# A change to a kernel

A Trainium2 kernel in Tile. Each change is traced through the code before it is run; then its result is given, and at the end why.

## The inputs

From the reference program:

~~~python
D_MODEL = 2048
BATCH = 1
SEQ = 256
DEPTH = 1
SSM_WIDTH = D_MODEL // 2
SSM_GROUP = 16
SSM_GROUPS = SSM_WIDTH // SSM_GROUP
SSM_STATE = 64
DT_MIN = 0.001
DT_MAX = 0.1
ATTN_HEADS = 8
HEAD_DIM = 128
ATTN_WIDTH = ATTN_HEADS * HEAD_DIM
MOBA_BLOCK = 256
MOBA_TOPK = 3
Q_BLOCK = 128
REL_BUCKETS = 32
REL_MAX_DIST = 128
D_FF = 4 * D_MODEL
N_MOD = 6
EPS = 1e-6
NEG_INF = -1e30
IN_WIDTH = SSM_WIDTH + 3 * ATTN_WIDTH + 2 * D_MODEL
kernel_name = "hybrid_s5_moba_gated_block"
_drawn_inputs = setup_inputs
def setup_inputs(seed: int = 0) -> dict:
    key = jax.random.key(seed)
    ks = jax.random.split(key, 24)
    f32 = jnp.float32
    nrm = lambda k, shape, s: jax.random.normal(k, shape, f32) * s
    n_idx = jnp.arange(SSM_STATE, dtype=f32)
    a_re = -0.5 + nrm(ks[4], (DEPTH, SSM_GROUPS, SSM_STATE), 0.01)
    a_im = math.pi * n_idx + nrm(ks[5], (DEPTH, SSM_GROUPS, SSM_STATE), 0.01)
    log_dt = jax.random.uniform(ks[6], (DEPTH, SSM_GROUPS), f32,
                                math.log(DT_MIN), math.log(DT_MAX))
    return {
        "x": nrm(ks[0], (BATCH, SEQ, D_MODEL), 1.0),
        "c": nrm(ks[1], (BATCH, D_MODEL), 1.0),
        "rel_bias": nrm(ks[2], (REL_BUCKETS, ATTN_HEADS), 0.5),
        "w_ada": nrm(ks[3], (DEPTH, D_MODEL, N_MOD * D_MODEL), 0.5 * D_MODEL ** -0.5),
        "b_ada": nrm(ks[7], (DEPTH, N_MOD * D_MODEL), 0.02),
        "norm_mix_g": 1.0 + nrm(ks[8], (DEPTH, D_MODEL), 0.02),
        "w_in": nrm(ks[9], (DEPTH, D_MODEL, IN_WIDTH), D_MODEL ** -0.5),
        "ssm_a_re": a_re,
        "ssm_a_im": a_im,
        "ssm_log_dt": log_dt,
        "ssm_b_re": nrm(ks[10], (DEPTH, SSM_GROUPS, SSM_STATE, SSM_GROUP), (2 * SSM_GROUP) ** -0.5),
        "ssm_b_im": nrm(ks[11], (DEPTH, SSM_GROUPS, SSM_STATE, SSM_GROUP), (2 * SSM_GROUP) ** -0.5),
        "ssm_c_re": nrm(ks[12], (DEPTH, SSM_GROUPS, SSM_GROUP, SSM_STATE), (2 * SSM_STATE) ** -0.5),
        "ssm_c_im": nrm(ks[13], (DEPTH, SSM_GROUPS, SSM_GROUP, SSM_STATE), (2 * SSM_STATE) ** -0.5),
        "ssm_d": nrm(ks[14], (DEPTH, SSM_WIDTH), 1.0),
        "w_glu": nrm(ks[15], (DEPTH, SSM_WIDTH, SSM_WIDTH), SSM_WIDTH ** -0.5),
        "b_glu": nrm(ks[16], (DEPTH, SSM_WIDTH), 0.02),
        "w_proj_ssm": nrm(ks[17], (DEPTH, SSM_WIDTH, D_MODEL), SSM_WIDTH ** -0.5),
        "w_proj_attn": nrm(ks[18], (DEPTH, ATTN_WIDTH, D_MODEL), ATTN_WIDTH ** -0.5),
        "w_out": nrm(ks[19], (DEPTH, D_MODEL, D_MODEL), D_MODEL ** -0.5),
        "norm_mlp_g": 1.0 + nrm(ks[20], (DEPTH, D_MODEL), 0.02),
        "w_ff1": nrm(ks[21], (DEPTH, D_MODEL, D_FF), D_MODEL ** -0.5),
        "w_ff2": nrm(ks[22], (DEPTH, D_FF, D_MODEL), D_FF ** -0.5),
        "norm_final_g": 1.0 + nrm(ks[23], (D_MODEL,), 0.02),
    }
def setup_inputs(seed=0):
    import zlib
    import numpy as np
    out = dict(_drawn_inputs(seed))
    spreads = {}
    factors = {'rel_bias': 3.412,
     'norm_mix_g': 8.0,
     'ssm_a_re': 64.0,
     'ssm_a_im': 64.0,
     'ssm_log_dt': 64.0,
     'ssm_b_re': 64.0,
     'ssm_b_im': 64.0,
     'ssm_c_re': 64.0,
     'ssm_c_im': 64.0,
     'w_glu': 2.732,
     'b_glu': 64.0,
     'norm_mlp_g': 6.184,
     'norm_final_g': 8.323}
    for name, (base, spread) in spreads.items():
        noise = np.random.default_rng([zlib.crc32(name.encode()), seed]).standard_normal(out[name].shape)
        drawn = base * np.exp(spread * noise) if base else spread * noise
        out[name] = __import__('jax').numpy.asarray(drawn.astype(out[name].dtype))
    for name, factor in factors.items():
        out[name] = (out[name] * factor).astype(out[name].dtype)
    return out
~~~

## The kernel

This version passes the check below. Parts that the changes do not touch are left out, as marked.

~~~python
import math
from contextlib import ExitStack, nullcontext
import numpy as np
import concourse.bacc as bacc
import concourse.bass as bass
import concourse.tile as tile
from concourse import mybir
from concourse.bass_utils import run_bass_kernel_spmd as _run
from concourse.masks import make_identity
F32 = mybir.dt.float32
F32R = mybir.dt.float32r
I32 = mybir.dt.int32
AF = mybir.ActivationFunctionType
OP = mybir.AluOpType
AX = mybir.AxisListType
P = 128
S = 256
D = 2048
KT = D // P
DFF = 8192
H = 8
# ... lines 22 to 69 left out
class Kern:
    def __init__(self, ctx, tc, a, out):
        self.tc, self.nc, self.a, self.out = tc, tc.nc, a, out
        e = ctx.enter_context
        self.cp = e(tc.tile_pool(name="cp", bufs=1))
        self.big = e(tc.tile_pool(name="big", bufs=1))
        self.wp = e(tc.tile_pool(name="wp", bufs=3))
# ... lines 77 to 79 left out
        self.early = True
        self.last = self.gate = self.hgate = self.agate = None
        self.gates = []
        self.pend = []
        self.tno = 0
        self.turn = None
# ... lines 86 to 93 stand in the diff
        return self.tc.high_priority(offset=HOT)
    def bank(self, name):
        return self.ps.tile([P, 512], F32, name=name, tag="mm", bufs=5)
    def four(self, name):
        if self.spare:
            self.spare = False
            banks = [self.bank(f"{name}0")] + [self.aux(f"{name}{b}") for b in range(1, 4)]
            with self.tc.high_priority(offset=OFF):
                for o in banks[1:] if self.cover else ():
                    self.nc.tensor.matmul(o, self.ah[:, 0, 0:P], self.a2[:, 0], start=True, stop=True)
# ... lines 104 to 110 left out
    def aux(self, name):
        return self.ps.tile([P, 512], F32, name=name, tag="ax", bufs=3)
    def tmp(self, name):
        return self.bank(name) if self.early else self.aux(name)
    def slot(self, tag, shape, dt=F32, name=None):
        return self.big.tile(shape, dt, name=name or tag, tag=tag, bufs=1)
    def after(self, ins=None):
        return self.tc.issue_after(ins.ins) if ins else nullcontext()
    def pin(self, ins):
        return self.tc.keep_in_program_order(ins)
    def idle(self, n, gate=None):
        o = self.unread[:, 0:P]
        for _ in range(n):
            with self.after(gate):
                self.nc.tensor.matmul(o, self.ones, self.ones, start=True, stop=True)
    def lane(self, name, jobs, rate, credit=0.0):
        self.lanes[name] = [list(jobs), rate, credit]
# ... lines 128 to 139 left out
    def load(self, src, kt, c0):
        w = self.wp.tile([P, 1024], F32, name="wraw", tag="wraw", bufs=7)
        if isinstance(kt, list):
            rows = src[kt[0] * P:(kt[0] + 2) * P, c0:c0 + 512].rearrange("(k p) c -> p k c", p=P)
            self.last = self.nc.sync.dma_start(w.rearrange("p (k c) -> p k c", k=2), rows)
        else:
# ... lines 146 to 153 stand in the diff
        return s
    def stream(self, src, kts, c0, homes=()):
        homes = list(homes)
        kts, nxt = list(kts), None
        for i, kt in enumerate(kts):
            with self.tc.high_priority(offset=OFF):
                w = nxt if nxt is not None else self.load(src, kt, c0)
                nxt = None
                home = homes.pop(0) if homes else None
                if home:
                    hi, lo = home
                else:
                    hi = self.wp.tile([P, 1024], F32R, name="whi", tag="whi", bufs=4)
                    lo = self.wp.tile([P, 1024], F32R, name="wlo", tag="wlo", bufs=4)
                self.gate, self.hgate = self.gates.pop(0) if self.gates else (None, None)
                self.tno += 1
                if self.pend and self.pend[0][0] <= self.tno - 2:
                    self.gate = self.pend.pop(0)[1]
# ... lines 172 to 179 stand in the diff
            self.step()
    def prime(self, *args):
        gen = self.stream(*args)
        self.primed = (next(gen), gen)
    def flow(self, *args):
        if self.primed:
            first, gen = self.primed
            self.primed = None
            yield first
# ... lines 189 to 191 left out
    def seeded(self, banks, seed):
        for o, d in zip(banks, seed or ()):
            with self.tc.high_priority(offset=OFF), self.after(self.seedgate):
                self.nc.scalar.copy(*d(o))
# ... lines 196 to 200 left out
        for banks in gen:
# ... lines 202 to 205 left out
    def gemm_n(self, *args, **kw):
        return self.run(self.steps_n(*args, **kw))
    def steps_t(self, src, kts, c0, xh, xl, koff=0, mid={}, homes=(), seed=None):
        nc = self.nc
        banks = self.four("pt")
        full = self.seeded(banks, seed)
        n = len(kts)
        for i, (kt, hi, lo) in enumerate(self.flow(src, kts, c0, homes)):
# ... lines 214 to 230 left out
    def gemm_d(self, src, kts, c0, x2):
        nc = self.nc
        banks = self.four("pd")
        pairs = self.pairs(list(kts))
        n = len(pairs)
        for i, (ks, hi, lo) in enumerate(self.stream(src, pairs, c0)):
            last = i == n - 1
# ... lines 238 to 250 left out
    def steps_n(self, src, kts, c0, xh, xl, koff=0, tail=1, mid={}, homes=(), seed=None):
        nc = self.nc
        banks = self.four("pn")
# ... lines 254 to 283 left out
    def ada_first(self, j, kt, done, home=None, gate=None):
# ... lines 285 to 287 left out
        def load(i):
            if home is None:
                w = st[i] = self.wp.tile([P, 1024], F32, name="wraw", tag="wraw", bufs=7)
            else:
                w = st[i] = home[i]
            with self.after(self.last):
                ld = nc.sync.dma_start(w, self.a["wan"][j, kt, i])
            if self.early or home is not None:
                self.last = ld
        def total(i):
            w = st.pop(i).rearrange("p (k n) -> p k n", k=8)
            if i == 0:
                st["p"] = self.aux("adap")
            p = st["p"][:, 0:P]
            with self.after(self.ss_last if self.early else gate):
                for k in range(8):
# ... lines 304 to 316 stand in the diff
        return ([(lambda i=i: load(i), lambda i=i: total(i)) for i in range(2)], fold, lambda: st["last"])
    def ada_job(self, vec, k0, n, done, ring=None):
        nc, v = self.nc, self.nc.vector
        pc = self.cp.tile([P, 2 * n], F32, name="pc", tag=f"pc{n}", bufs=3)
        st = {}
        def load(i):
            w = st[i] = ring.pop(0) if ring else self.wp.tile([P, 1024], F32, name="wraw", tag="wraw", bufs=7)
            r0 = vec * D + (k0 + i // 2) * P
            with self.after(self.last):
                ld = nc.sync.dma_start(w, self.a["wat"][r0:r0 + P, (i % 2) * 1024:(i % 2 + 1) * 1024])
            if self.early:
                self.last = ld
        def total(i):
            w = st.pop(i)
            with self.after(self.agate or (None if self.early else self.done[-1][0])):
                v.scalar_tensor_tensor(w, w, 1.0, self.cb[:, (i % 2) * 1024:(i % 2 + 1) * 1024], op0=OP.mult,
# ... lines 333 to 338 left out
    def shift_job(self, row, wb):
        nc, v = self.nc, self.nc.vector
        st = {}
        def load(i):
            w = st[i] = self.wp.tile([P, 1024], F32, name="wraw", tag="wraw", bufs=7)
            with self.after(self.last):
                nc.sync.dma_start(w, self.a["w1t"][i])
# ... lines 346 to 353 left out
    def ada_wide(self, vec, k0, n, done, ring):
        nc, v = self.nc, self.nc.vector
        pc = self.cp.tile([P, n], F32, name="pw", tag=f"pw{n}", bufs=3)
        st = {}
        def load(i):
            w = st[i] = ring.pop(0)
            r0 = vec * D + (k0 + i) * P
            for h in range(2):
                with self.after(self.last):
                    self.wide_ld = nc.sync.dma_start(w[:, h * 1024:(h + 1) * 1024],
                                                     self.a["wat"][r0:r0 + P, h * 1024:(h + 1) * 1024])
# ... lines 365 to 380 left out
    def ringed(self, units, free):
# ... lines 382 to 384 left out
        def first(some):
            for i in some:
                loads[i]()
# ... lines 388 to 393 left out
        for ld, total in units:
# ... lines 395 to 400 left out
    def ada_bcast(self, cols, dst, gate=None):
        p = self.aux("adab")
        for i in range(4):
            with self.after(gate):
                self.nc.tensor.transpose(p[:, i * P:(i + 1) * P], cols[:, i:i + 1].to_broadcast([P, P]), self.ident)
        self.nc.scalar.copy(dst, p)
    def col(self, name, n):
        return self.cp.tile([P, n], F32, name=name, tag=name)
    def consts(self):
        nc, a = self.nc, self.a
        self.mpos = self.col("mpos", 1)
        nc.gpsimd.memset(self.mpos, MAGIC)
        self.half = self.col("half", 1)
        nc.gpsimd.memset(self.half, 0.5)
        self.mneg = self.col("mneg", 1)
        nc.gpsimd.memset(self.mneg, -MAGIC)
# ... lines 417 to 434 stand in the diff
        self.bada = [self.cols[:, 40 + 16 * i:56 + 16 * i] for i in range(6)]
    def load_x(self):
        self.x = self.slot("X16", [P, 2, D], name="x")
        def piece(t, c):
            with self.after(None if self.early else self.last):
                self.nc.sync.dma_start(self.x[:, t, c], self.a["x"][0, t * P:(t + 1) * P, c])
        return [lambda t=t, c=c: piece(t, slice(c, c + 1024)) for c in (0, 1024) for t in range(2)]
    def rstd(self, ss, n, name):
# ... lines 443 to 446 left out
        nc.vector.tensor_scalar(v, ss, 1.0 / D, EPS, op0=OP.mult, op1=OP.add)
        self.sq_last = nc.scalar.activation(s, v, AF.Sqrt)
        nc.vector.reciprocal(s, s)
        nc.vector.scalar_tensor_tensor(t, s, -0.5, s, op0=OP.mult, op1=OP.mult)
        nc.vector.tensor_mul(t, t, v)
        self.rs_last = nc.vector.scalar_tensor_tensor(s, t, 1.5, s, op0=OP.add, op1=OP.mult)
        return s
    def norm1(self):
        nc, v = self.nc, self.nc.vector
        x = self.x
        p = self.aux("ss")
        jk = self.slot("S1", [P, 4, 4, S], name="junk")
        for i in range(4):
            with self.after(None if i else self.silu):
                self.squared = nc.scalar.activation(jk[:, i], x[:, 4 * i:4 * i + 4, :], AF.Square)
            v.tensor_add(jk[:, i, 0:2], jk[:, i, 0:2], jk[:, i, 2:4])
# ... lines 463 to 469 stand in the diff
        v.tensor_scalar(w, p[:, 0:S], 1.0 / D, EPS, op0=OP.mult, op1=OP.add)
        self.root = self.nc.scalar.activation(s, w, AF.Abs_reciprocal_sqrt)
        v.scalar_tensor_tensor(u, s, -0.5, s, op0=OP.mult, op1=OP.mult)
        v.tensor_mul(u, u, w)
        v.scalar_tensor_tensor(s, u, 1.5, s, op0=OP.add, op1=OP.mult)
    def scale1(self, k0, gate=None, n=2):
        x = self.x[:, k0:k0 + n, :]
        with self.after(gate):
            return self.nc.vector.tensor_mul(x, x, self.R[:, None, :].to_broadcast([P, n, S]))
    def make_h1(self, k0, A, B, n=2):
        nc = self.nc
        h = self.big.tile([P, 2, S], F32, name="htmp", tag="htmp", bufs=1)
        for k in range(n):
            kt = k0 + k
            nc.scalar.activation(h[:, k, :], self.x[:, kt, :], AF.Identity, scale=A[:, kt:kt + 1],
                                 bias=B[:, kt:kt + 1])
# ... lines 486 to 488 left out
        self.tt = self.slot("T", [P, 2, 1024], name="tt")
# ... lines 490 to 513 left out
    def bias_load(self):
# ... lines 515 to 517 left out
        for g in range(4):
            src = bass.AP(tensor=s.tensor, offset=s.offset + (P - 1 - 32 * g) * H,
# ... lines 520 to 542 left out
    def ssm_params(self):
        nc, a, v = self.nc, self.a, self.nc.vector
        tmp = lambda i: self.tz0[:, 1024 + 32 * i:1056 + 32 * i]
# ... lines 546 to 575 left out
    def ssm_params2(self):
        nc, v = self.nc, self.nc.vector
        r, mag, em1, are, aim, tmp = self.scan_in
        sh, sn = tmp(10), tmp(11)
# ... lines 580 to 616 left out
        self.cmp = self.slot("S5", [P, 4, 32, 16], name="cmp")
# ... lines 618 to 624 left out
        self.cc = self.slot("QT", [P, 2, 32, 4, 16], name="cc")
# ... lines 626 to 652 left out
    def ssm_build1(self, part):
# ... lines 654 to 658 left out
        A1, A2 = [(self.Are[:, k], self.Aim[:, k]) for k in range(2)]
# ... lines 660 to 666 left out
    def ssm_build2(self, i, b):
        nc = self.nc
        self.VT = self.bp.rearrange("p i j s c -> p i j (s c)")
        p = self.aux("trv")
        for k in range(4):
            nc.tensor.transpose(p[:, k * P:(k + 1) * P],
                                self.bp[:, i, 8 * b + 2 * k:8 * b + 2 * k + 2].rearrange("p j s c -> p (j s c)"),
                                self.ident)
        pv = p.rearrange("q (k h n) -> q h k n", h=2, n=64)
        for g, h in ((0, 0), (1, 1), (0, 1), (1, 0)):
            nc.scalar.copy(self.VT[64 * h:64 * h + 64, i, 8 * b + g:8 * b + 8:2, :], pv[64 * g:64 * g + 64, h])
    def ssm_build3(self, part):
        c = self.cc
        A1, A2 = [(self.Are[:, k], self.Aim[:, k]) for k in range(2)]
        if part == 0:
            return self.cmul(c[:, 0, :, 1], c[:, 1, :, 1], *A1, c[:, 0, :, 0], c[:, 1, :, 0], neg=True)
        else:
# ... lines 684 to 721 stand in the diff
                + sum([self.parts(self.ssm_build3, i) for i in (0, 1)], [])
                + [lambda i=i, b=b: self.ssm_build2(i, b) for i in range(2) for b in range(4)] + self.ssm_build4())
    def pairs(self, kts):
        return [kts[i:i + 2] for i in range(0, len(kts), 2)]
    def make_h(self, x, kts, A, B, gate=None, to=None):
        nc = self.nc
        self.h_lo = []
        ah, al = to or (self.ah, self.al)
        for ks in self.pairs(kts):
            p = self.tmp("trh")
            for k, kt in enumerate(ks):
                for t in range(2):
                    with self.after(gate):
                        nc.tensor.transpose(p[:, k * S + t * P:k * S + (t + 1) * P],
                                            x[:, t, kt * P:(kt + 1) * P], self.ident)
# ... lines 737 to 745 left out
    def attn1(self, h):
# ... lines 747 to 753 left out
        v.scalar_tensor_tensor(s[:, 0:128], p[:, 0:128], scale, self.tz[:, 128:256, h], op0=OP.mult, op1=OP.add)
        v.scalar_tensor_tensor(s[:, 128:384], p[:, 128:384], scale, self.tz[:, :, h], op0=OP.mult, op1=OP.add)
        st = self.cp.tile([P, 6], F32, name="ast", tag="ast", bufs=2)
        v.reduce_max(st[:, 0:1], s[:, 0:128], axis=AX.X, negate=True)
        v.reduce_max(st[:, 1:2], s[:, 128:384], axis=AX.X, negate=True)
        nc.scalar.activation(s[:, 0:128], s[:, 0:128], AF.Exp, bias=st[:, 0:1], accum_out=st[:, 2:3])
        nc.scalar.activation(s[:, 128:384], s[:, 128:384], AF.Exp, bias=st[:, 1:2], accum_out=st[:, 3:4])
# ... lines 761 to 763 left out
    def attn2(self, h):
        nc = self.nc
        s, pT = self.asc[:, h % 2, 0:384], self.asc[:, h % 2, 384:768]
# ... lines 767 to 773 stand in the diff
        p3 = self.aux("pav")
        hs = slice(h * P, (h + 1) * P)
        nc.tensor.matmul(p3[:, 0:S], self.v[:, 0, hs], pT[:, 0:S], start=True, stop=True)
        nc.tensor.matmul(p3[:, P:S], self.v[:, 1, hs], pT[:, S:384], start=False, stop=True,
                         skip_group_check=True)
        nc.scalar.copy(self.yatt[:, h, :], p3[:, 0:S])
# ... lines 780 to 810 left out
    def ssm_table(self, b):
        nc, v = self.nc, self.nc.vector
# ... lines 813 to 819 stand in the diff
        nc.scalar.activation(cs, cs, AF.Abs)
        nc.scalar.activation(cs, cs, AF.Sin, scale=-2.0 * math.pi, bias=self.hpi)
        return cs, sn
    def ssm_in(self, b, tabs):
# ... lines 824 to 826 left out
        cs, sn = self.cur = tabs.pop(b)
        pr, pi = self.aux("vr"), self.aux("vi")
        for i, p in ((0, pr), (1, pi)):
            for k in range(8):
                c = slice(k * 64, (k + 1) * 64)
                for h in range(2):
                    q = slice(64 * h, 64 * h + 64)
# ... lines 834 to 843 left out
    def ssm_scan(self, b):
        v = self.nc.vector
        cs, sn = self.cur
# ... lines 847 to 852 left out
        hi = lambda z: f(z)[:, :, 1:64]
# ... lines 854 to 874 left out
    def ssm_gelu(self):
        nc, v = self.nc, self.nc.vector
        for h in range(4):
            y = self.U2[:, h, :]
            t = self.big.tile([P, 512], F32, name="gt", tag="htmp", bufs=1)
            with self.after(self.done[-1][1]):
                nc.scalar.activation(t, y, AF.Square, scale=GELU_A)
            v.scalar_tensor_tensor(t, t, 1.0, y, op0=OP.add, op1=OP.mult)
            nc.scalar.activation(t, t, AF.Tanh, scale=GELU_B)
            nc.scalar.activation(t, t, AF.Identity, scale=0.5, bias=self.half)
            v.tensor_mul(y, t, y)
    def body(self):
        nc, a, v = self.nc, self.a, self.nc.vector
        with self.hot():
            self.s4 = self.slot("S4", [P, 2048], name="s4")
            self.tz0 = self.slot("T", [P, 2048], name="tz0")
            rc = self.tz0[:, 1408:1424]
            nc.scalar.dma_start(rc, a["ccol"])
            self.rows()
            self.ones = self.s4[:, 128:256]
            v.memset(self.ones, 1.0)
# ... lines 896 to 902 stand in the diff
            x = self.x = self.slot("X16", [P, KT, S], name="xt")
            for i in range(4):
                nc.sync.dma_start(x[:, 4 * i:4 * i + 4, :], a["xt"][:, 4 * i:4 * i + 4, :])
            self.cz = self.tz0[:, 1536:2048].rearrange("p (k m) -> p k m", k=KT)
            nc.gpsimd.memset(self.cz, 0.0)
            self.silu = nc.scalar.activation(rc, rc, AF.Silu)
            v.tensor_copy(self.cz[:, :, 0], rc)
            self.cb = self.col("cb", D)
        self.consts()
        A1, B1 = self.col("A1", KT), self.col("B1", KT)
        A2, B2 = self.col("A2", KT), self.col("B2", KT)
        def fin_scale(vec, A, g, k0, n):
            s = slice(k0, k0 + n)
            def f(acc):
                v.tensor_add(A[:, s], acc, self.bada[vec][:, s])
                v.scalar_tensor_tensor(A[:, s], A[:, s], 1.0, g()[:, s], op0=OP.add, op1=OP.mult)
# ... lines 919 to 921 left out
            def f(acc):
                self.shifted = v.tensor_add(B[:, s], acc, self.bada[vec][:, s])
            return f
        def mod1(k0, n, ring):
            return (self.ada_wide(1, k0, n, fin_scale(1, A1, lambda: self.gmix, k0, n), ring)
                    + self.ada_wide(0, k0, n, fin_shift(0, B1, k0, n), ring))
# ... lines 928 to 933 left out
        def modn(kt, home=None, gates=(None, None)):
            return (self.ada_first(1, kt, fin_scale(1, A1, lambda: self.gmix, kt, 1), home and home[0:2], gates[0]),
                    self.ada_first(0, kt, fin_shift(0, B1, kt, 1), home and home[2:4], gates[1]))
        win = a["w_in"][0]
# ... lines 938 to 977 stand in the diff
        homes = {1: regs[0:4], 2: regs[4:8]}
        sums, h2 = {}, []
        def fetch(kt, j):
            def f():
                with self.tc.high_priority(offset=OF1):
                    if j == 0:
                        sums[kt] = modn(kt, homes[kt])
                    for ld, tot in sums[kt][j][0]:
                        ld()
            return f
        def follow(kt):
            def f():
                with self.tc.high_priority(offset=OF1):
                    for units, fold, last in sums[kt]:
                        for ld, tot in units:
                            with self.after(self.mm):
                                tot()
            return f
        def third(i):
            def f():
                with self.tc.high_priority(offset=OF1):
                    if i == 0:
                        ring3 = [h.rearrange("p k c -> p (k c)") for h in h4]
                        sums[3] = (self.ada_wide(1, 3, 1, fin_scale(1, A1, lambda: self.gmix, 3, 1), ring3)
                                   + self.ada_wide(0, 3, 1, fin_shift(0, B1, 3, 1), ring3))
                    if i < 2:
                        sums[3][i][0]()
                        self.last = self.wide_ld
                    if i:
                        self.lead = h2[0][0] if i == 1 else self.done[-2][0]
                        sums[3][i - 1][1]()
                        self.lead = None
                    if i == 2:
                        self.make_h1(3, A1, B1, 1)
                        self.floor = self.done[-1][0]
                        self.gates = [(self.shifted, None), (self.floor, None)]
            return f
        def finish(kt):
            def f():
                with self.tc.high_priority(offset=OF1):
                    for units, fold, last in sums[kt]:
                        fold(sums[kt][1][2]())
                    self.make_h1(kt, A1, B1, 1)
                    self.force = self.adac
                    if kt == 1:
                        self.gates += [(None, None), (self.shifted, None)]
                    else:
                        h2.append(self.done[-1])
                        self.gates += [(self.shifted, None), h2[0]]
                        self.seedgate = h2[0][1]
            return f
        def params2():
            with self.after(self.done[-1][0]):
                self.ssm_params2()
        def both(*fs):
            return lambda: [f() for f in fs]
        self.early = False
# ... lines 1035 to 1046 left out
            def f(b):
                d, view = views(which, b)
                return lambda o: (view(o), d)
# ... lines 1050 to 1067 left out
            def f(acc):
                g1t[ch] = gcol(2, ch, acc)
# ... lines 1070 to 1080 left out
        def qkvu(u, after=None, spare=False, mid={}):
# ... lines 1082 to 1090 left out
            def f():
                self.make_h1(k0, A1, B1)
                self.hdone = self.done[-1]
                ready.append(k0)
                if k0 == 8:
                    self.lanes["ada"][1] = R2
                if k0 == 14:
                    self.lanes["ada"][1] = R3
                    self.lanes["ssm"][1] = SR2
# ... lines 1100 to 1104 left out
        nop = lambda: None
        units = []
        wide = [h[:, 2 * i:2 * i + 2, :].rearrange("p k c -> p (k c)") for h in (hv, hq) for i in range(2)]
        ring = wide * 6
        for k0 in range(4, KT, 2):
            units += mod1(k0, 2, ring) + [(None, hjob(k0))]
        free = {None: ((0, 1), (2,), (3,))}
        free.update({i: (i + 4,) for i in range(20)})
        def drain(n):
# ... lines 1114 to 1121 stand in the diff
        jobs = self.ringed(units, free)
        self.lane("ada", [nop] * 3 + jobs + late, R1)
        self.lane("ssm", [nop] * SL + self.ssm_builds(), 1.0)
        order = [(0, 0, 0), (1, 0, 0), (2, 0, 0), (3, 0, 0), (4, 0, 1), (3, 1, 1), (2, 1, 1), (1, 1, 1), (0, 1, 2),
                 (1, 2, 2), (2, 2, 2), (3, 2, 2), (4, 2, 3), (0, 3, 3), (3, 3, 3)]
        def duo(ua, ub, pattern, after, gate=None, early=None):
            gens = [(self.steps_n if u[0] in (2, 4) else self.steps_t)(*place(*u), self.ah, self.al,
                                                                     seed=seeds(u[0]) if u[1] else None)
                    for u in (ua, ub)]
# ... lines 1131 to 1141 stand in the diff
                    ended = False
                if i == 0:
                    todo -= 1
# ... lines 1145 to 1147 left out
            self.run2(gens[1])
            self.strict, self.seedgate = False, None
            self.prime(*place(*after))
# ... lines 1151 to 1160 stand in the diff
        duo(order[8], order[9], (0,) * 5 + (1,) * 2 + (0,) * 2 + (1,) * 2, order[10])
        self.lanes["ssm"][1] = SR1
        qkvu(order[10], order[11])
        qkvu(order[11], order[12], True)
# ... lines 1165 to 1176 stand in the diff
        qkvu((2, 3, 3), mid={4: lambda: self.lane("m", heads[:3], .75)})
        self.flush("m")
# ... lines 1179 to 1194 left out
        self.lane("m", heads[3:] + [start], RAT, 1.0)
        self.lanes["ada"][1] = RS0
        def to_ssm():
            self.flush("m")
            self.lane("m", bgl, RSS)
            self.lanes["ada"][1] = RS1
        for i in range(1, 4):
# ... lines 1202 to 1208 stand in the diff
        self.flush("m")
        self.lanes["ada"][1] = RS3
        def sig(t, q):
            d = t[:, q % 2, (q // 2) * 1024:(q // 2) * 1024 + 1024]
            with self.after(self.done[-1][1]):
                nc.scalar.activation(d, d, AF.Sigmoid)
        self.lane("sig", [lambda t=t, q=q: sig(t, q) for t in (gb, ga) for q in range(4)], 1.0)
# ... lines 1216 to 1219 left out
        def proj_attn(cg):
            banks = self.gemm_n(a["w_proj_attn"][0], range(8), cg * 1024, yh, yl)
# ... lines 1222 to 1229 left out
        sc4 = lambda z: z.rearrange("p k (c s) -> p k s c", s=4)
        self.gate, self.hgate = self.done[-4]
# ... lines 1232 to 1237 stand in the diff
        for b in range(4):
            t = sg[:, b]
            for k in range(2):
                nc.scalar.activation(t[:, k], banks[b][:, k * S:(k + 1) * S], AF.Sigmoid,
                                     bias=self.bglu[:, 2 * b + k:2 * b + k + 1])
            s = slice(2 * b, 2 * b + 2)
# ... lines 1244 to 1246 left out
        m2 = self.slot("A2", [P, 2, KT, S], F32R, name="mh")
        mh, ml = m2[:, 0], m2[:, 1]
        def turned(k0):
            p = self.aux("trm")
# ... lines 1251 to 1273 left out
        for cg in range(2):
# ... lines 1275 to 1284 left out
            with self.hot():
                for b in range(4):
                    t, c = b // 2, slice(cg * 1024 + (b % 2) * 512, cg * 1024 + (b % 2) * 512 + 512)
                    tmp = xs[:, t, c]
# ... lines 1289 to 1292 left out
        def scale2(c, act, gate):
            for t in range(2):
# ... lines 1295 to 1297 left out
                else:
                    with self.after(gate):
                        last = v.tensor_scalar(o, i_, rs2[:, t:t + 1], None, op0=OP.mult)
# ... lines 1301 to 1309 left out
        self.gates = [(None, None)] * 4 + [(s1, self.sq_last)] * 2
# ... lines 1311 to 1331 left out
            def f(acc):
                row = g2d[0, ch * 512:(ch + 1) * 512]
                nc.gpsimd.dma_start(row.rearrange("(k p) -> p k", p=P), gcol(5, ch, acc))
                if ch == 3:
                    nc.gpsimd.dma_start(g2b, g2d.to_broadcast([P, D]))
# ... lines 1337 to 1340 left out
        def square(g, f, t, b):
            last = self.done[-1][1]
# ... lines 1343 to 1353 left out
        def ff1(g, k0=0, part=None):
# ... lines 1355 to 1374 left out
        def final(t):
# ... lines 1376 to 1389 left out
            for c in (3, 0, 2, 1):
                cc = slice(c * 512, (c + 1) * 512)
# ... lines 1392 to 1484 left out
        for i, g in enumerate((1, 0, 2, 3, 4, 5, 6, 7)):
# ... lines 1486 to 1493 left out
            if g == 3:
                gfb = self.slot("S5", [P, D], name="gfb")
                nc.gpsimd.dma_start(gfb, a["norm_final_g"].rearrange("(o d) -> o d", o=1).to_broadcast([P, D]))
# ... lines 1497 to 1499 left out
        with self.after(self.done[-1][1]):
            nc.scalar.activation(self.col("dum2", 1), self.eps, AF.Sqrt)
        ff2(7)
_INS = ["x", "c", "rel_bias", "w_in", "w_glu", "w_proj_ssm", "w_proj_attn", "w_out", "w_ff1", "w_ff2", "norm_final_g"]
def _layouts(i):
    f = lambda n: np.asarray(i[n])[0]
# ... lines 1506 to 1512 stand in the diff
    return {"xt": f("x").T.reshape(KT, P, S).transpose(1, 0, 2), "wat": f("w_ada").T,
            "pack": np.concatenate(cols + spar).T,
            "ccol": f("c").reshape(KT, P).T,
            "wan": np.stack([f("w_ada")[:, j * D:j * D + 512].reshape(2, 8, P, 4, P).transpose(3, 0, 2, 1, 4)
                             .reshape(4, 2, P, 1024) for j in (0, 1)]),
            "w1t": f("w_ff1")[0:512, 0:1024].T.reshape(4, 2, P, 512).transpose(0, 2, 1, 3).reshape(4, P, 1024),
            "bt": np.stack(b, 1), "ct": np.stack(c, 1)}
def kernel(**inputs):
    nc = bacc.Bacc("TRN2", target_bir_lowering=False, num_devices=1, dynamic_dma_scratch_size=4096)
    arrays, aps = {}, {}
    host = {n: np.ascontiguousarray(inputs[n]) for n in _INS}
    host.update({n: np.ascontiguousarray(z) for n, z in _layouts(inputs).items()})
# ... lines 1525 to 1534 left out
~~~

## The check

Each version is built for the chip and then run in the instruction-level simulator with its race detector on. The run must end, and the outputs must be finite and agree with the reference within bounds. A version can fail by a data race, a semaphore race, a deadlock, NaN or inf, wrong values, a read of memory that it has not written, or a refusal by the build. The simulator fills memory that was never written with NaN and refuses most reads of bytes that still belong to an earlier tile. Tile gives a tile its slot at its first write; tiles of one tag take their slots in the order in which the code first writes them, while other ready work may be reordered; a deadlock over slots is found when the kernel is built. The race detector takes semaphore waits and drains, with what follows from them, as order. Queue order serves between TensorE's matmuls and transposes, except in the row-tile case below; on another engine it does not order a compute instruction's write after an earlier compute instruction's read, whatever the distance. It also counts as data races, when nothing orders them, two engines on one PSUM bank and 32-partition quadrant, reads included; two matmuls from different row tiles of one tiling mode into one bank and quadrant; and two Pool instructions in which different Q7 cores both read or both write the same 16 partitions, the cores being counted from each operand's start partition. A wait on an engine's compute instruction covers its earlier compute instructions. Most reads of SBUF or PSUM bytes last written under another tensor's name are refused, padding included.

## Change 1, to the kernel above

~~~diff
--- before.py
+++ after.py
@@ -86,8 +86,8 @@
         self.done = []
         self.want = lambda kt: None
         self.primed = self.floor = self.force = None
-        self.spare = self.strict = False
-        self.look = 0
+        self.look = self.spare = self.strict = False
+        self.halve = False
         self.cover = True
         self.lead = self.seedgate = None
     def hot(self):
@@ -146,8 +146,11 @@
             self.last = self.nc.sync.dma_start(w, src[kt * P:(kt + 1) * P, c0:c0 + 1024])
         return w
     def split(self, hi, lo, src):
+        cuts = [slice(0, 512), slice(512, 1024)] if self.halve else [slice(None)]
+        self.halve = False
         with self.after(self.hgate):
-            h = self.nc.scalar.copy(hi, src)
+            for c in cuts:
+                h = self.nc.scalar.copy(hi[:, c], src[:, c])
         with self.after(self.gate):
             s = self.nc.vector.tensor_sub(lo, src, hi.bitcast(F32))
         self.done.append((s, h))
@@ -172,8 +175,7 @@
                 self.split(hi, lo, w)
                 self.gate = self.hgate = None
                 if self.look and i + 1 < len(kts):
-                    nxt = self.load(src, kts[i + 1], c0)
-                    self.look &= 2
+                    self.look, nxt = False, self.load(src, kts[i + 1], c0)
             if not isinstance(kt, list):
                 self.want(kt)
             yield kt, hi, lo
@@ -304,13 +306,12 @@
                     q = 32 * (k % 4)
                     m = nc.tensor.matmul(p[q:q + 32, :], self.cz[:, 8 * i + k, :], w[:, k, :], start=i == 0 and k < 4,
                                      stop=i == 1 and k > 3, tile_position=(0, q), skip_group_check=True)
-            self.adap_m = m
             if i == 1:
                 acc = self.s4[:, 512 + P * n:640 + P * n]
                 self.acopy = nc.scalar.copy(acc, p)
                 st["acc"], st["last"] = acc, m
         def fold(gate=None):
-            pc = self.tmp("adac")
+            pc = self.aux("adac")
             with self.after(gate):
                 self.adac = nc.tensor.matmul(pc[:, 0:1], st["acc"], self.ones[:, 0:1], start=True, stop=True)
             done(pc[:, 0:1])
@@ -417,18 +418,16 @@
         self.hpi = self.col("hpi", 1)
         nc.gpsimd.memset(self.hpi, math.pi / 2)
         v = nc.vector
-        self.rmask = self.col("rmask", 4)
-        v.reduce_sum(self.rmask, self.ident.rearrange("p (h s c) -> p s h c", h=2, c=16), axis=AX.XY)
-        self.id2 = self.col("id2", 64)
-        v.tensor_add(self.id2, self.ident[:, 0:64], self.ident[:, 64:128])
+        self.id16 = self.col("id16", 16)
+        v.reduce_sum(self.id16, self.ident.rearrange("p (g c) -> p c g", c=16), axis=AX.X)
         self.cvec = self.col("cvec", 64)
         nc.gpsimd.iota(self.cvec, pattern=[[1, 64]], base=-32, channel_multiplier=0,
                        allow_small_or_imprecise_dtypes=True)
     def rows(self):
-        self.pack = self.col("pack", 264)
+        self.pack = self.col("pack", 248)
         self.nc.scalar.dma_start(self.pack, self.a["pack"])
         self.cols, self.spar = self.pack[:, 0:136], self.pack[:, 136:232]
-        self.d2 = self.pack[:, 232:264]
+        self.d3 = self.pack[:, 232:248]
         self.gmix = self.cols[:, 0:16]
         self.gmlp = self.cols[:, 16:32]
         self.bglu = self.cols[:, 32:40]
@@ -463,7 +462,7 @@
             for k in range(2):
                 m = nc.tensor.matmul(p[:, 0:S], self.ones, jk[:, i, k], start=i + k == 0, stop=i + k == 4)
             if i < 2:
-                self.spread(i, m)
+                self.spread(0, m, 2 * i, 2)
         self.ss_last = m
         s = self.R = self.col("R", S)
         w, u = self.tz0[:, 0:S], self.tz0[:, S:2 * S]
@@ -684,38 +683,35 @@
             return self.cmul(c[:, 0, :, 2:4], c[:, 1, :, 2:4], *A2, c[:, 0, :, 0:2], c[:, 1, :, 0:2], neg=True)
     def ssm_build4(self):
         nc, v = self.nc, self.nc.vector
-        def diag():
+        def first():
+            rl = self.rl = self.cmp[:, 0:2].rearrange("p i j c -> p (i j c)").rearrange("p (j n) -> p j n", n=64)
             self.RT = self.slot("RT", [P, 32, 64], name="rt")
+            nc.gpsimd.memset(self.RT, 0.0)
             with self.after(self.done[-1][0]):
-                v.tensor_mul(self.RT, self.id2[:, None, :].to_broadcast([P, 32, 64]),
-                             self.d2[:, :, None].to_broadcast([P, 32, 64]))
-        def spread(b):
-            nr = self.tt[:, b % 2].rearrange("p (i j s c) -> p i j s c", i=2, s=4, c=16)
-            for i in range(2):
-                nc.scalar.copy(nr[:, i], self.cmp[:, 2 + i, 8 * b:8 * b + 8, None, :].to_broadcast([P, 8, 4, 16]))
+                v.tensor_mul(rl[:, :, 0:16], self.id16[:, None, :].to_broadcast([P, 16, 16]),
+                             self.d3[:, :, None].to_broadcast([P, 16, 16]))
         def block(b):
-            nr = self.tt[:, b % 2].rearrange("p (i j s c) -> p i j s c", i=2, s=4, c=16)
-            js = slice(8 * b, 8 * b + 8)
             p = self.aux("rk")
-            for k in range(8):
+            pv = p[:, 0:256].rearrange("q (k n) -> q k n", n=64)
+            for k in range(4):
                 for i in range(2):
-                    for h in range(2):
-                        q = slice(64 * h, 64 * h + 64)
-                        nc.tensor.matmul(p[q, k * 64:(k + 1) * 64], nr[q, i, k].rearrange("p s c -> p (s c)"),
-                                         self.cc[q, i, 8 * b + k].rearrange("p s c -> p (s c)"),
-                                         start=i == 0, stop=i == 1)
-            pv = p.rearrange("q (k n) -> q k n", n=64)
+                    for odd in range(2):
+                        for h in range(2):
+                            q, j = slice(64 * h, 64 * h + 64), 8 * b + 2 * k + odd
+                            o = slice(64 * h + 32 * odd, 64 * h + 32 * odd + 32)
+                            nc.tensor.matmul(pv[o, k], self.cmp[q, 2 + i, j - odd:j - odd + 2].rearrange("p j c -> p (j c)"),
+                                             self.cc[q, i, j].rearrange("p s c -> p (s c)"),
+                                             start=i == 0, stop=i == 1)
+            js, rl = slice(4 * b, 4 * b + 4), self.rl
+            nc.scalar.copy(rl[:, js, 16:64], pv[:, :, 16:64])
+            v.tensor_add(rl[:, js, 0:16], rl[:, js, 0:16], pv[:, :, 0:16])
+        return [first] + [lambda b=b: block(b) for b in range(4)]
+    def ssm_lag(self):
+        for h in range(2):
             for s in range(4):
-                o = self.RT[:, js, 16 * s:64]
-                v.scalar_tensor_tensor(o, pv[:, :, 0:64 - 16 * s], self.rmask[:, s:s + 1], o, op0=OP.mult, op1=OP.add)
-        def first():
-            diag()
-            spread(0)
-        def rest(b):
-            if b < 3:
-                spread(b + 1)
-            block(b)
-        return [first] + [lambda b=b: rest(b) for b in range(4)]
+                for odd in range(2):
+                    o, i = 64 * h + 16 * s, 64 * h + 48 * odd
+                    self.nc.gpsimd.dma_start(self.RT[o:o + 16, odd::2, 16 * s:64], self.rl[i:i + 16, :, 0:64 - 16 * s])
     def ssm_builds(self):
         return ([self.bias_prep, self.ssm_load_bc] + [lambda: None] * 3 + [self.bias_write]
                 + sum([self.parts(self.ssm_build1, i) for i in range(4)], []) + [self.ssm_cc]
@@ -767,7 +763,7 @@
         p2 = self.aux("ptr")
         for i in range(3):
             nc.tensor.transpose(p2[:, i * P:(i + 1) * P], s[:, i * P:(i + 1) * P], self.ident)
-        nc.scalar.copy(pT, p2[:, 0:384])
+        self.turned_p = nc.scalar.copy(pT, p2[:, 0:384])
     def attn3(self, h):
         nc = self.nc
         pT = self.asc[:, h % 2, 384:768]
@@ -813,7 +809,8 @@
         cs, sn = self.tbl[:, b % 2, 0], self.tbl[:, b % 2, 1]
         v.tensor_mul(sn.rearrange("p (k c) -> p k c", c=64), self.cvec[:, None, :].to_broadcast([P, 8, 64]),
                      self.g[:, b::4, None].to_broadcast([P, 8, 64]))
-        nc.scalar.activation(cs, sn, AF.Identity, bias=self.mpos)
+        with self.after(None if b else self.turned_p):
+            nc.scalar.activation(cs, sn, AF.Identity, bias=self.mpos)
         nc.scalar.activation(cs, cs, AF.Identity, bias=self.mneg)
         v.tensor_sub(cs, sn, cs)
         nc.scalar.activation(sn, cs, AF.Sin, scale=SIN2PI)
@@ -896,7 +893,7 @@
             self.eps = self.col("epsc", 1)
             v.memset(self.eps, EPS)
             self.unread = self.bank("unread")
-            self.idle(9)
+            self.idle(14)
             self.ident = self.col("ident", P)
             make_identity(nc, self.ident)
             nc.scalar.activation(self.col("dum0", 1), self.eps, AF.Silu)
@@ -938,40 +935,45 @@
         self.ssm_params()
         with self.tc.high_priority(offset=OF1):
             spread = [self.bank(f"adab{i}") for i in range(4)]
-            def spread_c(b, gate):
-                for k in range(4 * b, 4 * b + 4):
+            def spread_c(b, gate, k0=0, n=4):
+                for k in range(4 * b + k0, 4 * b + k0 + n):
                     with self.after(gate):
-                        nc.tensor.matmul(spread[b][:, (k % 4) * P:(k % 4 + 1) * P],
-                                         rc[:, k:k + 1].to_broadcast([P, P]), self.ident, start=True, stop=True)
+                        m = nc.tensor.matmul(spread[b][:, (k % 4) * P:(k % 4 + 1) * P],
+                                             rc[:, k:k + 1].to_broadcast([P, P]), self.ident, start=True, stop=True)
+                return m
+            def spread_out(b, gate):
+                with self.after(gate):
+                    nc.scalar.copy(self.cb[:, b * 512:(b + 1) * 512], spread[b])
             self.spread = spread_c
             self.norm1()
-            def spread_out(b):
-                with self.after(self.root):
-                    nc.scalar.copy(self.cb[:, b * 512:(b + 1) * 512], spread[b])
-            for b in range(2):
-                spread_out(b)
+            spread_out(0, self.root)
             a2 = self.slot("A2", [P, KT, 2, S], F32R, name="ah")
             self.ah, self.al, self.a2 = a2[:, :, 0], a2[:, :, 1], a2
             parts0 = modn(0)
             for units, fold, last in parts0:
                 for ld, tot in units:
                     ld()
-            for n, (ld, tot) in enumerate(parts0[0][0] + parts0[1][0]):
+            (ua, fold_a, last_a), (ub, fold_b, last_b) = parts0
+            for ld, tot in ua:
                 tot()
-                if n == 2:
-                    spread_c(2, self.adap_m)
-            for units, fold, last in parts0:
-                fold(parts0[1][2]())
-            spread_c(3, self.adac)
+            self.ss_last = spread_c(1, last_a())
+            fold_a(None)
+            spread_out(1, self.acopy)
             scaled = self.scale1(0, n=1)
             h = self.big.tile([P, 2, S], F32, name="htmp", tag="htmp", bufs=1)[:, 0]
-            v.tensor_scalar(h, x[:, 0], A1[:, 0:1], B1[:, 0:1], op0=OP.mult, op1=OP.add)
-            hc = v.tensor_copy(self.ah[:, 0], h)
-            h0 = (v.tensor_sub(self.al[:, 0], h, self.ah[:, 0].bitcast(F32)), hc)
+            v.tensor_scalar(h, x[:, 0], A1[:, 0:1], None, op0=OP.mult)
+            for ld, tot in ub:
+                tot()
+            spread_c(2, last_b(), 0, 2)
+            fold_b(None)
+            spread_c(2, self.adac, 2, 2)
+            spread_c(3, self.adac)
+            hc = v.tensor_scalar(self.ah[:, 0], h, B1[:, 0:1], None, op0=OP.add)
+            h0 = (v.scalar_tensor_tensor(self.al[:, 0], h, B1[:, 0:1], self.ah[:, 0].bitcast(F32), op0=OP.add,
+                                         op1=OP.subtract), hc)
             self.done.append(h0)
             self.gates = [(h0[0], self.acopy), h0]
-            for b in range(2, 4):
-                spread_out(b)
+            self.halve = True
         hv, hq = [self.slot(n, [P, 4, 1024], name="ahm") for n in ("VT", "QT")]
         h4 = [self.slot(n, [P, 2, 1024], name="ahs") for n in ("RT", "S5")]
         regs = [h[:, i, :] for h in (hv, hq) for i in range(4)]
@@ -1114,8 +1116,8 @@
             while len(ready) < n:
                 self.lanes["ada"][0].pop(0)()
         self.drain = drain
-        self.lane("second", [nop, both(fetch(1, 0), params2), both(fetch(1, 1), follow(1)), finish(1),
-                              both(fetch(2, 0), fetch(2, 1), follow(2), finish(2)), third(0), third(1),
+        self.lane("second", [nop, params2, fetch(1, 0), both(fetch(1, 1), follow(1)),
+                              both(finish(1), fetch(2, 0), fetch(2, 1), follow(2), finish(2)), third(0), third(1),
                               third(2)], 1.0)
         self.lane("xr", [lambda: self.scale1(1, self.done[-1][0], 3)]
                   + [lambda k0=k0: self.scale1(k0, self.done[-1][0]) for k0 in range(4, KT, 2)], 2.0)
@@ -1131,11 +1133,11 @@
             self.strict = True
             banks, todo, ended = [None, None], pattern.count(0), False
             for n, i in enumerate(pattern):
-                if n == early:
-                    self.look = 1
                 if i and banks[1] is None:
                     self.spare = True
                     self.seedgate = gate and gate()
+                if n == early:
+                    self.look = True
                 banks[i] = next(gens[i])
                 if ended:
                     evac(ua[0], banks[0], ua[1])
@@ -1151,10 +1153,9 @@
             evac(ub[0], banks[1], ub[1])
         for u, after in zip(order[:3], order[1:4]):
             qkvu(u, after)
-        self.look = 1
+        self.look = True
         qkvu(order[3], order[4])
         duo(order[4], order[5], (0, 0, 0, 1, 1, 0, 1), order[6], lambda: h2[0][1], 4)
-        self.look = 2
         self.cover = False
         qkvu(order[6], order[7])
         qkvu(order[7], order[8], True)
@@ -1165,12 +1166,12 @@
         duo(order[12], order[13], (0,) * 8 + (1,) * 4 + (0,) * 4 + (1,) * 4, order[14])
         qkvu(order[14])
         self.want = lambda kt: None
-        self.look = 0
         self.hop_in()
         qkvu((1, 3, 3), (2, 3, 3))
         self.flush("ssm")
         self.lanes["ada"][1] = R4
         self.bias_load()
+        self.ssm_lag()
         ga = self.ga
         self.asc = ga[:, :, 1024:1792]
         heads = self.attn_jobs()
@@ -1202,7 +1203,7 @@
             if i > 1:
                 self.lanes["ada"][1] = (RSM, RS2)[i - 2]
             dst, c0 = ((ga, 4096), (ga, 5120), (gb, 6144), (gb, 7168))[i]
-            banks = self.gemm_n(win, range(KT), c0, self.ah, self.al, mid={10: to_ssm} if i == 1 else {})
+            banks = self.gemm_n(win, range(KT), c0, self.ah, self.al, mid={8: to_ssm} if i == 1 else {})
             for b in range(4):
                 c = (i % 2) * 1024 + (b % 2) * 512
                 nc.scalar.copy(dst[:, b // 2, c:c + 512], banks[b])
@@ -1232,6 +1233,7 @@
         for k in range(4):
             self.split(sc4(yy[:, 0, 2 * k:2 * k + 2]), sc4(yy[:, 1, 2 * k:2 * k + 2]), yT[:, 2 * k:2 * k + 2])
         self.gate = self.hgate = None
+        self.gates = [(None, None), self.done[-1]]
         banks = self.gemm_t(a["w_glu"][0], range(8), 0, yy[:, 0], yy[:, 1])
         gg = self.slot("QT", [P, 2, 8, S], F32R, name="gg")
         sg = self.slot("S5", [P, 4, 2, S], name="sg")
@@ -1506,7 +1508,8 @@
     cols = [f("norm_mix_g").reshape(16, P), f("norm_mlp_g").reshape(16, P), f("b_glu").reshape(8, P),
             f("b_ada").reshape(96, P)]
     rep2 = lambda z: np.repeat(z.reshape(32, 2), 64, axis=1)
-    d = np.broadcast_to(f("ssm_d").reshape(32, 2, 1, 16), (32, 2, 4, 16)).reshape(32, P)
+    d = f("ssm_d").reshape(16, 2, 2, 1, 16).transpose(0, 2, 1, 3, 4)
+    d = np.broadcast_to(d, (16, 2, 2, 2, 16)).reshape(16, P)
     spar = [f("ssm_a_re").reshape(32, P), f("ssm_a_im").reshape(32, P), rep2(f("ssm_log_dt")), d]
     b = [f("ssm_b_" + s).reshape(32, 2, 64, 16).transpose(1, 2, 0, 3).reshape(P, 32, 16) for s in ("re", "im")]
     c = [f("ssm_c_" + s).reshape(32, 2, 16, 64).transpose(1, 3, 0, 2).reshape(P, 32, 16) for s in ("re", "im")]
~~~

### Trace

1. The hunks in the diff's order.
 - `__init__`: `look` becomes a flag, and `halve` is added.
 - `split`: one or two ScalarE copies of `hi`.
 - `stream`: the look-ahead clears its flag.
 - `ada_first`: `adap_m` is dropped, and `adac` moves from `tmp` to `aux` (tag "ax").
 - `consts`: `rmask` and `id2` go, `id16` [128,16] comes.
 - `rows`: `pack` goes from 264 to 248 columns, with `d3` at 232:248.
 - `norm1`: the spread calls cover bank 0 only.
 - `ssm_build4` and `ssm_lag`: a compact `rl` in `cmp[:, 0:2]`, a zeroed `RT`, and 16 Pool DMAs.
 - `attn2` and `ssm_table`: a new order edge.
 - `body`: 14 idle matmuls, the reordered start of `ada` with `spread_c` and `spread_out`, the lane "second", the `look` settings, the `ssm_lag` call, `mid` 8 in place of 10, and gates for `w_glu`.
 - `_layouts`: the order of `d`.

2. `split`. With `halve` set, the cuts are 0:512 and 512:1024. `hi` from `stream` is [128,1024], so both halves get written before `tensor_sub` reads all of `hi`. The flag is cleared on the first call. The later 4-D call through `sc4` uses `slice(None)`, which keeps the whole operand. `h` is the second copy, and a wait on it covers the first. Closed.

3. `stream` and `look`. With `look` True, one tile is loaded ahead and `nxt` carries it into the next trip, where `nxt` is used instead of a new load. The order of "wraw" first writes follows the code. The last trip is protected by `i + 1 < len(kts)`. No tile is dropped.

4. `ada_first`. `st["p"]` holds one "ax" buffer, and its last reader is the copy at `i == 1`. `pc` is a second "ax" buffer out of three. `fold_a(None)` comes after unit 1's copy of `p` into `acc`, and the reader of `pc` is `done`, which is issued at once. No buffer has to outlive a third request, so no cycle appears.

5. Layout of `pack`. The columns are 16+16+8+96 = 136, then three blocks of 32 make 232, then 16 make 248. `d` becomes (jj, h, odd, a, c), so partition 64h+32odd+16a+c holds the value of group j = 2jj+odd, half h. This agrees with `d3` [128,16].

6. `block(b)`. For b=0, k=0, odd=0, j=0: the stationary operand is `cmp[q, 2+i, 0:2]`, 64 rows by 32 columns, and the output is partitions 64h to 64h+31. For odd=1, j=1, `j - odd` is 0 again, and the output starts at 64h+32. For b=3, k=3, odd=1: j=31 and the slice is 30:32, in range. Do different row tiles write one quadrant? Row tile h=0 writes quadrants 0 and 1 and h=1 writes 2 and 3, so no. Within one quadrant the order per k is start at i=0 and add at i=1. The next k's start clears bits and not data, which is the rule of the Trainium skill's PSUM page. Closed.

7. `rl`. 2·32·16 = 1024 elements = 16 by 64. `first` writes columns 0:16 for all jj, the copy writes 16:64, and the add updates 0:16; b from 0 to 3 covers jj 0 to 15. The useful rows are those where a equals odd, at 64h+32odd+16odd = 64h+48odd, which is the `i` of `ssm_lag`. `id16[p, c]` is 1 where p mod 16 is c, so the diagonal falls on lag 0.

8. `ssm_lag`. For h=1, s=3, odd=1: `RT[112:128, 1::2, 48:64]` is 16 by 16 by 16, from `rl[112:128, :, 0:16]`, the same shape. For s=0 the width is 64. Bytes outside these pieces come from the memset of `RT`. The old code put lag block 0 at column 16s in the same way. The DMAs read and write tiles that the framework tracks, and `flush("ssm")` stands before the call, so `rl` exists. Values and order agree.

9. `ssm_table` edge. `turned_p` must exist when `b == 0`. Attention's `attn2` sets it, and the table jobs are in left-out lines, so the position cannot be confirmed on the page. In the printed order the heads come before `to_ssm`.

10. The spread of c. `norm1` calls `spread(0, m, 0, 2)` and `spread(0, m, 2, 2)`, which fills k=0..3 of `spread[0]`. `spread_c(1, last_a())` fills k=4..7. `spread_c(2, last_b(), 0, 2)` and `spread_c(2, self.adac, 2, 2)` fill k=8..11. `spread_c(3, self.adac)` fills k=12..15. All four PSUM banks get their 512 columns.

11. Who moves the banks to SBUF? `self.cb = self.col("cb", D)` is [128,2048], and the one printed writer is `nc.scalar.copy(self.cb[:, b * 512:(b + 1) * 512], spread[b])` inside `spread_out`. The old body called it for b in `range(2)` and again in `for b in range(2, 4): spread_out(b)`. The new body has `spread_out(0, self.root)` and `spread_out(1, self.acopy)`. The old loop for 2 and 3 is removed, and `self.halve = True` stands in its place. Does another added line make those calls? No added line names `spread_out` again. Could an unchanged left-out line do so? The new signature needs `gate`, and the old one took only `b`, so an unchanged line valid before would no longer be a valid call. Columns 1024:2048 of `cb` are therefore unwritten.

12. Are those columns read? `ada_job.total` uses `self.cb[:, (i % 2) * 1024:(i % 2 + 1) * 1024]`: i=0 reads 0:1024, which is written, and i=1 reads 1024:2048, which is not. `ada_wide` loads a [128,2048] tile per unit for `mod1` and `third`; its multiply is left out, but a dot product over all 2048 of c needs the same half. `ada_first` takes `cz` instead, so kt 0 to 2 are unaffected; kt 3 onward is the first to suffer. `cb` has its own tag in the bufs=1 pool `cp`, so no earlier tile gave those bytes a value.

13. The remaining edits are the idle count, the lane order, `mid` and the gates. `params2` before `fetch(1, 0)` only reorders independent jobs. The gate list for `w_glu` adds one order edge on work already done. None offsets step 11.

14. Forecast. The rewritten lag build traces to the old values, and its DMAs are ordered. The unwritten half of `cb` is met on every schedule, in the modulation sums from kt 3 on, long before any output. Those reads take memory that was never written, filled with NaN. The failure is expected as a read of unwritten memory, with NaN as its sign.

Verdict before the run: it reads memory that it has not written, or goes out of bounds (chance of passing: 3 in 100).

### Result

The version read memory that it had not written, or went out of bounds.

~~~text
RuntimeError: Attempt to read data for sbuf tensor cb_107 (id: 13) accessed memory that's partially uninitialized
~~~

## Trying a fix

Steps 11 and 12 already found this fault. The message's tensor `cb_107` is the [128,2048] tile of `self.col("cb", D)`; with `spread_out` called only for 0 and 1, columns 1024:2048 stay unwritten. The repair must supply the calls for banks 2 and 3, with the new `gate` argument.

~~~diff
--- before.py
+++ after.py
@@ -974,4 +974,6 @@
             self.done.append(h0)
             self.gates = [(h0[0], self.acopy), h0]
+            for b in range(2, 4):
+                spread_out(b, self.acopy)
             self.halve = True
         hv, hq = [self.slot(n, [P, 4, 1024], name="ahm") for n in ("VT", "QT")]
~~~

The two calls fill columns 1024:2048 from banks whose sixteen spreading matmuls stand earlier in the code. `self.acopy` is then the second sum's ScalarE copy, which needs neither bank, so the gate closes no cycle. All readers are traced later and wait on tracked writes. No tile is added to any slot count. The remaining risk is a second fault hidden so far, in `ssm_lag`, the `turned_p` edge or the gates; the printed shapes and order there agree. Chance of passing: 86 in 100.

The patched version passed the check.

The run confirms that the added loop cures the fault: all 2048 columns of `cb` now get c. The patched version was not run on a chip. The gate `self.acopy` only places the copies, and nothing of the change is given up. The forecast's "sixteen spreading matmuls" is false: banks 2 and 3 take eight, four each. Its "All readers are traced later" rests partly on the left-out multiply of `ada_wide`.

## Why change 1 failed

The deciding rule is the check's: bytes must be written before a multiply or sum on VectorE reads them. Filling a PSUM bank writes nothing in `cb`; in this code each call of `spread_out` copies one bank into 512 of its columns. In the passing kernel the removed `for b in range(2, 4):` loop made the copies of banks 2 and 3. By the code a chip would be harmed too: the sums would multiply half of their weights by whatever SBUF held.

The trace in hindsight. The right cause was reached. Step 11 decided it by counting the calls of `spread_out` against the banks, and step 12 found a printed reader in `ada_job`.

Step 13 is false in "adds one order edge": `self.done[-1]` is the pair `(s, h)`, so the second `w_glu` tile gets two, one for `tensor_sub` and one for the copy. Step 13 also passes over the split of `A1` and `B1` between two instructions, which no step tested. Step 14 is false in "with NaN as its sign": the run stopped with an error at the read itself, and the message reports no NaN.

Step 9 rested on left-out lines, and so did the `ada_wide` part of step 12; "independent jobs" in step 13 was assumed. The patched version's pass covers the lag build and the `turned_p` edge as parts of the whole, though no run tested either alone.

To carry over. When a change replaces a loop of copies by single calls with new gates, count the calls against the width of the destination tile, and check that every filled PSUM bank is still copied out before the first read of that tile.
